# A change to a kernel

A Trainium2 kernel in raw Bass. Each change is traced through the code before it is run; then its result is given, and at the end why.

## The inputs

From the reference program:

~~~python
D_MODEL = 1024
BATCH = 1
SEQ = 256
DEPTH = 2
N_HEADS = 8
N_KV_HEADS = 2
HEAD_DIM = 128
Q_GROUP = N_HEADS // N_KV_HEADS
WINDOW = 128
BLOCK = 128
ROPE_THETA = 500000.0
ROPE_DIM = HEAD_DIM // 4
D_RNN = D_MODEL
N_RNN_BLOCKS = 4
RNN_BLOCK_W = D_RNN // N_RNN_BLOCKS
RNN_CONV_W = 4
RG_C = 8.0
D_FF = 3 * D_MODEL
FFN_CONV_W = 3
D_PLE = 256
LN_EPS = 1e-5
DN_ALPHA = (2 * DEPTH) ** 0.25
DN_BETA = (8 * DEPTH) ** -0.25
Q_WIDTH = N_HEADS * HEAD_DIM
KV_WIDTH = N_KV_HEADS * HEAD_DIM
IN_SIZES = (Q_WIDTH, KV_WIDTH, KV_WIDTH, D_RNN, D_RNN, D_MODEL, D_MODEL)
D_IN = sum(IN_SIZES)
kernel_name = "hybrid_swa_rglru_bidir_encoder"
_drawn_inputs = setup_inputs
def setup_inputs(seed: int = 0) -> dict:
    key = jax.random.key(seed)
    ks = jax.random.split(key, 32)
    f32 = jnp.float32
    L = DEPTH
    def nrm(k, shape, scale):
        return jax.random.normal(k, shape, f32) * scale
    rad = jax.random.uniform(ks[10], (L, 2, D_RNN), f32, 0.9, 0.999)
    return {
        "x": jax.random.normal(ks[0], (BATCH, SEQ, D_MODEL), f32),
        "p": jax.random.normal(ks[1], (DEPTH, BATCH, SEQ, D_PLE), f32),
        "ln_in_g": 1.0 + nrm(ks[2], (D_MODEL,), 0.02),
        "ln_in_b": nrm(ks[3], (D_MODEL,), 0.02),
        "w_in": nrm(ks[4], (L, D_MODEL, D_IN), D_MODEL ** -0.5),
        "attn_sink": nrm(ks[5], (L, N_HEADS), 0.5),
        "rnn_conv_w": nrm(ks[6], (L, 2, RNN_CONV_W, D_RNN), RNN_CONV_W ** -0.5),
        "rnn_conv_b": nrm(ks[7], (L, 2, D_RNN), 0.02),
        "rg_w_a": nrm(ks[8], (L, 2, N_RNN_BLOCKS, RNN_BLOCK_W, RNN_BLOCK_W), RNN_BLOCK_W ** -0.5),
        "rg_b_a": nrm(ks[9], (L, 2, D_RNN), 0.02),
        "rg_w_x": nrm(ks[11], (L, 2, N_RNN_BLOCKS, RNN_BLOCK_W, RNN_BLOCK_W), RNN_BLOCK_W ** -0.5),
        "rg_b_x": nrm(ks[12], (L, 2, D_RNN), 0.02),
        "rg_lambda": jnp.log(rad) - jnp.log1p(-rad),
        "w_proj_attn": nrm(ks[13], (L, Q_WIDTH, D_MODEL), Q_WIDTH ** -0.5),
        "w_proj_rnn": nrm(ks[14], (L, D_RNN, D_MODEL), D_RNN ** -0.5),
        "w_out": nrm(ks[15], (L, D_MODEL, D_MODEL), DN_BETA * D_MODEL ** -0.5),
        "ln1_g": 1.0 + nrm(ks[16], (L, D_MODEL), 0.02),
        "ln1_b": nrm(ks[17], (L, D_MODEL), 0.02),
        "w_up": nrm(ks[18], (L, D_MODEL, 2 * D_FF), D_MODEL ** -0.5),
        "ffn_conv_w": nrm(ks[19], (L, FFN_CONV_W, D_FF), FFN_CONV_W ** -0.5),
        "ffn_conv_b": nrm(ks[20], (L, D_FF), 0.02),
        "w_down": nrm(ks[21], (L, D_FF, D_MODEL), DN_BETA * D_FF ** -0.5),
        "w_ple": nrm(ks[22], (L, D_PLE, D_MODEL), DN_BETA * D_PLE ** -0.5),
        "w_ple_gate": nrm(ks[23], (L, D_MODEL, D_MODEL), D_MODEL ** -0.5),
        "ln2_g": 1.0 + nrm(ks[24], (L, D_MODEL), 0.02),
        "ln2_b": nrm(ks[25], (L, D_MODEL), 0.02),
    }
def setup_inputs(seed=0):
    import zlib
    import numpy as np
    out = dict(_drawn_inputs(seed))
    spreads = {}
    factors = {'ln_in_g': 2.684,
     'attn_sink': 64.0,
     'rnn_conv_b': 5.351,
     'rg_b_a': 41.678,
     'rg_b_x': 31.023,
     'ffn_conv_b': 8.0,
     'ln_in_b': 4.951}
    for name, (base, spread) in spreads.items():
        noise = np.random.default_rng([zlib.crc32(name.encode()), seed]).standard_normal(out[name].shape)
        drawn = base * np.exp(spread * noise) if base else spread * noise
        out[name] = __import__('jax').numpy.asarray(drawn.astype(out[name].dtype))
    for name, factor in factors.items():
        out[name] = (out[name] * factor).astype(out[name].dtype)
    return out
~~~

## The kernel

This version passes the check below. Parts that the changes do not touch are left out, as marked.

~~~python
from contextlib import ExitStack
import numpy as np
import concourse.bass as bass
from concourse import mybir
F32 = mybir.dt.float32
F32R = mybir.dt.float32r
I32 = mybir.dt.int32
ALU = mybir.AluOpType
ACT = mybir.ActivationFunctionType
AX_X = mybir.AxisListType.X
P = 128
DEPTH, SEQ, D = 2, 256, 1024
HEADS, KV_HEADS, HEAD_DIM = 8, 2, 128
GROUP = HEADS // KV_HEADS
# ... lines 15 to 20 left out
KT = D // P
# ... lines 22 to 28 left out
LN_EPS = 1e-5
# ... lines 30 to 39 left out
UNITS = {
# ... lines 41 to 71 left out
W_SLOTS = 5
STATE_HOME, RNN_HOME = W_SLOTS, W_SLOTS + 1
HOMES = W_SLOTS + 2
# ... lines 75 to 83 left out
    at = n - ITEM[l, "q0", 0]
# ... lines 85 to 91 left out
HOME, FORMER, LOADED = [], [], []
# ... lines 93 to 160 left out
QK_PAIRS = (4, 0, 1, 2, 3)
GROUPS = 2 * RNN_BLOCKS // 2
ROUNDS = KV_HEADS * TT
LAST_PIECES = ((0, 512), (512, 768), (768, 1024))
# ... lines 165 to 170 stand in the diff
    rope_step=6, qk_turned=5, qk_ready=5,
    scores=ROUNDS, soft_step=6 * ROUNDS, exp_done=5 * ROUNDS, probs=ROUNDS, probs_turned=ROUNDS,
    probs_back=ROUNDS, mixed=ROUNDS, attn_hi=ROUNDS, attn_ready=ROUNDS,
    param_step=16, param_exp=1, conv_base=8, conv_step=48, rin_hi=8, rin_ready=8,
    decay=16, pair_ready=8, m2_done=8, gated=8, root=GROUPS, rg_step=3 * GROUPS, scanned=GROUPS,
# ... lines 176 to 180 left out
def hybrid_encoder(nc, a, out):
    with ExitStack() as ctx:
        def sb(name, shape, dt=F32):
            return ctx.enter_context(nc.sbuf_tensor("sb_" + name, shape, dt))
        def sem(name):
            return ctx.enter_context(nc.semaphore(name))
# ... lines 187 to 192 left out
        w_lo, at = sb_at("w_lo", [P, W_SLOTS, 2048], F32R)
        raw = again("raw", [P, W_SLOTS, 2048], F32, at)
        x_both = sb("x_both", [P, KT, 2, SEQ], F32R)
        x_hi, x_lo = x_both[:, :, 0, :], x_both[:, :, 1, :]
        a_hi = sb("a_hi", [P, KT, SEQ], F32R)
        a_lo = sb("a_lo", [P, KT, SEQ], F32R)
        r_hi = sb("r_hi", [P, KT, SEQ], F32R)
        r_lo, at = sb_at("r_lo", [P, KT, SEQ], F32R)
        r_raw = again("r_raw", [P, KT * SEQ], F32, at)
        h = sb("h", [P, TT, D])
        lnp = sb("lnp", [P, 2, D])
        qk, at = sb_at("qk", [P, TT, QK_HEADS, HEAD_DIM])
        v_hi = again("v_hi", [P, TT, KV_HEADS, HEAD_DIM], F32R, at + 4 * KT * SEQ)
        v, at = sb_at("v", [P, TT, KV_HEADS, HEAD_DIM])
        v_lo = again("v_lo", [P, TT, KV_HEADS, HEAD_DIM], F32R, at)
        qkT, at = sb_at("qkT", [P, QK_HEADS, SEQ], F32R)
# ... lines 209 to 212 left out
        hb, at = sb_at("hb", [P, KT, SEQ])
# ... lines 214 to 217 left out
        soft = sb("soft", [P, GROUP, SEQ])
        pT, at = sb_at("pT", [P, TT, GROUP, P])
        p_hi = again("p_hi", [P, TT, GROUP, P], F32R, at)
        scan_in, at = sb_at("scan_in", [P, 2, 4, SEQ])
# ... lines 222 to 243 left out
        raw_at = [raw[:, i] for i in range(W_SLOTS)] + [whole(hb[:, :, :]), r_raw[:, :]]
        hi_at = [w_hi[:, i] for i in range(W_SLOTS)] + [scan_hi[:, :], whole(r_hi[:, :, :])]
        lo_at = [w_lo[:, i] for i in range(W_SLOTS)] + [hb_lo[:, :], whole(r_lo[:, :, :])]
        masks = sb("masks", [P, 2, P])
        ident = sb("ident", [P, P])
        st = sb("st", [P, TT, 4, 6])
        mv = sb("mv", [P, TT, 8])
# ... lines 251 to 253 left out
        s_raw = [sem(f"raw_loaded{i}") for i in range(HOMES)]
        s_emptied = [sem(f"bank_emptied{i}") for i in range(4)]
        s_split = sem("split")
        s_hi_part = sem("hi_part")
        s_products = sem("products")
        s_ln_step = sem("ln_step")
        s_ln_norm = sem("ln_norm")
        s_x_turned = sem("x_turned")
        s_x_hi = sem("x_hi")
# ... lines 263 to 289 left out
        s_root = sem("root")
# ... lines 291 to 306 left out
        s_f_ready = sem("f_ready")
        s_added = sem("added")
        s_ple_step = sem("ple_step")
# ... lines 310 to 315 stand in the diff
        s_small = sem("rnn_params_loaded")
        s_ffnp = sem("ffn_params_loaded")
        s_p = sem("p_loaded")
        s_const = sem("constants")
# ... lines 320 to 325 left out
        def value(name, l, count):
            return l * PER[name] + count + BASE.get(name, 0)
# ... lines 328 to 342 left out
        def first_norm_bank(row, c):
            return bank_of(0, f"q{c}", 1) if row else misc[:, 2 + c, :]
        def qk_lo_of(pair):
            first = 2 * pair
            if first < HEADS:
                return a_lo[:, first:first + 2, :]
# ... lines 349 to 355 stand in the diff
            def item_source(n):
                l, name, part = ITEMS[n]
                kind, src, first = UNITS[name]
# ... lines 359 to 369 left out
            def load_item(n):
                former = FORMER[n]
                if former == "state":
                    sp.wait_ge(s_rnn_ready, value("rnn_ready", ITEMS[n][0], 2))
                elif former == "rnn":
                    sp.wait_ge(s_products, PRODUCT[ITEMS[n][0], "pr1", 1])
                elif former is not None:
                    sp.wait_ge(s_products, last_product(former))
                home = HOME[n]
                parts = item_source(n)
                step = item_size(n) // len(parts)
                for i, src in enumerate(parts):
                    dst = raw_at[home][:, i * step:(i + 1) * step].rearrange("p (k n) -> p k n", k=src.shape[1])
                    sp.dma_start(dst, src).then_inc(s_raw[home], 16)
            def load_norm(l, n):
                if n == 0:
                    sp.wait_ge(s_ln_norm, value("ln_norm", l, 0))
# ... lines 387 to 401 stand in the diff
                for n in range(head + 1, head + 3):
                    load_item(n)
                sp.wait_ge(s_rnn_ready, value("rnn_ready", l, 0))
                sp.dma_start(rnnp[:], a["rnnp"][bass.ds(l, 1)].rearrange("a p d k c -> p (a d) k c")
                             ).then_inc(s_small, 16)
                sp.dma_start(sink[:], a["attn_sink"][bass.ds(l, 1)].to_broadcast((P, HEADS))).then_inc(s_small, 16)
                for n in range(head + 3, ITEM[l, "gr0", 0]):
                    load_item(n)
                sp.wait_ge(s_f_ready, value("f_ready", l, 0))
                sp.dma_start(ffnp[:], a["ffnp"][bass.ds(l, 1)].rearrange("a p k c -> p (a k) c")
# ... lines 412 to 415 left out
                sp.dma_start(p_in, a["p"][bass.ds(l, 1), 0].rearrange("a (t q) c -> q (a t) c", q=P)
# ... lines 417 to 419 left out
            sp.wait_ge(s_ln_norm, value("ln_norm", DEPTH, 0))
            sp.dma_start(lnp[:], a["ln"][2 * DEPTH:2 * DEPTH + 1].to_broadcast((P, 2, D))).then_inc(s_lnp, 16)
            for t in range(TT):
                for i, (begin, end) in enumerate(LAST_PIECES):
                    sp.wait_ge(s_last_ready, len(LAST_PIECES) * t + i + 1)
                    sp.dma_start(out[0, t * P:(t + 1) * P, begin:end], h[:, t, begin:end]).then_inc(s_out, 16)
# ... lines 426 to 435 stand in the diff
                                    base=0, pattern=[[-1, P]], channel_multiplier=1).then_inc(s_const, 1)
            nc.gpsimd.affine_select(out=masks[:, 1, :], in_=masks[:, 1, :], compare_op=ALU.is_ge, fill=MASKED,
                                    base=0, pattern=[[1, P]], channel_multiplier=-1).then_inc(s_const, 1)
        @block.tensor
        def _(pe):
# ... lines 441 to 444 left out
            def weights(l, name, part):
                n = ITEM[l, name, part]
                pe.wait_ge(s_split, n + 1)
                return hi_at[HOME[n]], lo_at[HOME[n]]
            def token_part(l, name, hh, t, left):
# ... lines 450 to 452 left out
                for k in range(4):
                    kk = 4 * hh + k
                    cols = slice(512 * k, 512 * k + 512)
# ... lines 456 to 569 left out
                            pe.wait_ge(s_f_ready, value("f_ready", l, 2 * LAST + 2))
                        down_part(l, LAST, 1, t, [c]).then_inc(s_products, 1)
                        if (t, c) == (1, 0) and l + 1 < DEPTH:
                            turn_h(l + 1, 0, 0, [1])
# ... lines 574 to 581 stand in the diff
                if first:
                    pe.wait_ge(s_emptied[RING[l, name, t][0]], free(l, name, t))
                if x is x_hi:
                    pe.wait_ge(s_x_hi, value("x_hi", l, ready))
                else:
                    x_ready(l, ready)
# ... lines 588 to 596 stand in the diff
                    last = nc.tensor.matmul(bank_of(l, name, t), x_hi[:, 4 * hh + k, t * P:(t + 1) * P],
# ... lines 598 to 618 stand in the diff
                    high_passes(l, "q1", 1, t, 2 + 2 * t)
                for name in ("q0", "q1"):
                    low_pass(l, name, 0, 0)
                    low_pass(l, name, 0, 1).then_inc(s_products, 1)
                    low_pass(l, name, 1, 0).then_inc(s_products, 1)
                    low_pass(l, name, 1, 1).then_inc(s_products, 1)
            def query_units(l):
                x = (x_hi, x_lo)
                x_ready(l, 1)
                token_part(l, "q0", 0, 0, x)
                x_ready(l, 2)
                token_part(l, "q0", 1, 0, x).then_inc(s_products, 1)
                turn_h(l, 0, 1, [0])
                token_part(l, "q1", 0, 0, x)
                turn_h(l, 0, 1, [1])
                x_ready(l, 3)
                token_part(l, "q0", 0, 1, x).then_inc(s_products, 1)
                x_ready(l, 4)
                token_part(l, "q0", 1, 1, x).then_inc(s_products, 1)
                token_part(l, "q1", 0, 1, x).then_inc(s_products, 1)
                for t in range(TT):
                    token_part(l, "q1", 1, t, x).then_inc(s_products, 1)
# ... lines 641 to 646 left out
            def turn_h(l, norm, t, halves=(0, 1)):
                for c in halves:
                    pe.wait_ge(s_ln_norm, value("ln_norm", l, 2 * (TT * norm + t) + c + 1))
# ... lines 650 to 663 left out
            def scores(l, r):
# ... lines 665 to 672 left out
                for i in range(GROUP):
                    head = GROUP * g + i
                    last = three(misc[:, i // 2, SEQ * (i % 2):SEQ * (i % 2 + 1)],
                                 [x[:, head, b * P:(b + 1) * P] for x in (qkT, a_lo)], keys, True, True)
                last.then_inc(s_scores, 1)
            def turn_probs(l, r):
# ... lines 679 to 683 left out
                for kb in range(TT):
                    for i in range(GROUP):
                        last = turn(misc[:, 2 + kb, i * P:(i + 1) * P], soft[:, i, kb * P:(kb + 1) * P])
                last.then_inc(s_probs_turned, 1)
            def mix_values(l, r):
                pe.wait_ge(s_v_ready, value("v_ready", l, 1))
                pe.wait_ge(s_probs_lo, value("probs_lo", l, r + 1))
                for kb in range(TT):
                    last = three(misc[:, 2, :], [x[:, kb, r // TT, :] for x in (v_hi, v_lo)],
# ... lines 693 to 700 stand in the diff
                rnn = (r_hi, r_lo)
                if l == 0:
                    first_query_units(l)
# ... lines 704 to 706 left out
                for i, name in enumerate(WITH_BLOCK):
                    half = feature_half if UNITS[name][0] == "feature" else mixer_token_half
                    half(l, name, 0)
# ... lines 710 to 714 left out
                    half(l, name, 1)
# ... lines 716 to 775 left out
                last_down_units(l)
        @block.scalar
        def _(act):
# ... lines 779 to 790 stand in the diff
                    split[0] += 1
            def x_parts(l, count, banks, scale):
                for i, (t, c) in enumerate(banks):
                    act.wait_ge(s_x_turned, value("x_turned", l, count + i + 1))
                    nc.scalar.activation(x_hi[:, 4 * c:4 * c + 4, t * P:(t + 1) * P], misc[:, 2 * t + c, :].rearrange("p (k t) -> p k t", k=4), ACT.Copy,
                                         scale=scale).then_inc(s_x_hi, 1)
# ... lines 797 to 852 left out
            def root(l, g):
                act.wait_ge(s_m2_done, value("m2_done", l, 2 * g + 2))
                nc.scalar.activation(root_m[:, :, :], root_m[:, :, :], ACT.Sqrt, scale=0.25).then_inc(s_root, 1)
# ... lines 856 to 875 left out
            def take_second(l, j, unit, hh):
# ... lines 877 to 883 left out
                nc.scalar.copy(half_of(name)[:, hh], ring[:, pair:pair + 2, SEQ:2 * SEQ]).then_inc(s_taken, 1)
# ... lines 885 to 912 left out
            def unit_out(l, name):
                for t in range(TT):
                    if name in ("q0", "q1"):
                        i = int(name[1])
                        out_of(l, name, t, qk[:, t, 4 * i:4 * i + 4, :].rearrange("p h d -> p (h d)"), ACT.Copy)
                    elif name == "kv":
                        act.wait_ge(s_products, PRODUCT[l, "kv", t])
                        nc.scalar.copy(qk[:, t, HEADS:QK_HEADS, :].rearrange("p h d -> p (h d)"),
                                       bank_of(l, "kv", t)[:, 0:KV_WIDTH])
                        nc.scalar.copy(v[:, t].rearrange("p h d -> p (h d)"),
# ... lines 923 to 929 left out
                out_of(l, f"xr{unit}", hh, xT[:, at:at + 2, :].rearrange("p k s -> p (k s)"), ACT.Copy)
            def yr_out(l, unit, hh, func):
                at = 4 * unit + 2 * hh
# ... lines 933 to 950 stand in the diff
                    act.dma_start(rope[:], a["rope"]).then_inc(s_rope, 16)
                split_to(l, "q0", 1)
                unit_out(l, "q0")
                split_to(l, "q1", 0)
                act.wait_ge(s_param_step, value("param_step", l, 1))
                nc.scalar.activation(lam_t[:, 1], lam_t[:, 0], ACT.Exp).then_inc(s_param_exp, 1)
                split_to(l, "q1", 1)
                unit_out(l, "q1")
# ... lines 959 to 1063 left out
                if l + 1 < DEPTH:
                    split_to(l + 1, "q1", 0, 0)
            for t in range(TT):
                act.wait_ge(s_last_step, LAST_STEPS * t + 8)
                nc.scalar.activation(mv[:, t, 2:3], mv[:, t, 2:3], ACT.Sqrt).then_inc(s_last_root, 1)
        @block.vector
        def _(dve):
            def split_lo(n):
                home, size = HOME[n], item_size(n)
                dve.wait_ge(s_hi_part, n + 1)
                nc.vector.tensor_tensor(lo_at[home][:, 0:size], raw_at[home][:, 0:size],
                                        hi_at[home][:, 0:size].bitcast(F32), ALU.subtract).then_inc(s_split, 1)
            split = [0]
            def split_to(l, name, part, ahead=AHEAD):
                while split[0] <= min(ITEM[l, name, part] + ahead, len(ITEMS) - 1):
                    split_lo(split[0])
                    split[0] += 1
            def norm_step(l, n, t, k):
                dve.wait_ge(s_ln_step, value("ln_step", l, STATS_DONE[n][t] + k))
            def norm_stats(l, n, t, c):
                nc.vector.bn_stats(st[:, t, c, :], h[:, t, 512 * c:512 * c + 512]).then_inc(s_ln_step, 1)
# ... lines 1085 to 1090 stand in the diff
                nc.vector.bn_aggr(mv[:, t, 0:2], st[:, t, 0:2]).then_inc(s_ln_step, 1)
                norm_step(l, n, t, 1)
                mean, var = mv[:, t, 0:1], mv[:, t, 1:2]
                var_eps, nhalf, y, u = (mv[:, t, i:i + 1] for i in range(2, 6))
                nc.vector.tensor_scalar(var_eps, var, LN_EPS, None, ALU.add).then_inc(s_ln_step, 1)
                nc.vector.tensor_scalar(nhalf, var, LN_EPS, -0.5, ALU.add, ALU.mult).then_inc(s_ln_step, 1)
                norm_step(l, n, t, 2)
                nc.vector.tensor_scalar(y.bitcast(I32), var_eps.bitcast(I32), -0.5, RSQRT_MAGIC,
                                        ALU.mult, ALU.add).then_inc(s_ln_step, 1)
                for i in range(3):
                    norm_step(l, n, t, 4 + 2 * i)
                    nc.vector.scalar_tensor_tensor(out=u, in0=y, scalar=y, in1=nhalf, op0=ALU.mult,
                                                   op1=ALU.mult).then_inc(s_ln_step, 1)
                    norm_step(l, n, t, 5 + 2 * i)
                    nc.vector.scalar_tensor_tensor(out=y, in0=u, scalar=1.5, in1=y, op0=ALU.add,
                                                   op1=ALU.mult).then_inc(s_ln_step, 1)
            def norm_apply(l, n, t):
                mean, y = mv[:, t, 0:1], mv[:, t, 4:5]
# ... lines 1109 to 1126 stand in the diff
                        dve.wait_ge(s_ple_step, value("ple_step", l, 0))
                    dve.wait_ge(s_products, PRODUCT[l - 1, f"d{LAST}", (t, c)])
                    at = h[:, t, 512 * c:512 * c + 512]
                    nc.vector.tensor_tensor(at, at, misc[:, 2 * t + c, :], ALU.add).then_inc(s_added, 1)
                    dve.wait_ge(s_added, value("added", l - 1, 2 * t + c + 1))
                norm_stats(l, 0, t, c)
            def last_norm(t):
                def step(k):
                    dve.wait_ge(s_last_step, LAST_STEPS * t + k)
                if t == 0:
                    dve.wait_ge(s_ple_step, value("ple_step", DEPTH, 0))
                if t == 1:
                    dve.wait_ge(s_products, PRODUCT[DEPTH - 1, f"d{LAST - 1}", 1])
                    at = h[:, 1, 512:1024]
                    nc.vector.tensor_tensor(at, at, misc[:, 3, :], ALU.add).then_inc(s_last_columns, 1)
                for i, (begin, end) in enumerate(LAST_PIECES):
# ... lines 1143 to 1151 left out
                    nc.vector.tensor_tensor(at, at, bank, ALU.add).then_inc(s_last_step, 1)
                    step(2 * i + 1)
                    nc.vector.bn_stats(st[:, t, i, :], at).then_inc(s_last_step, 1)
                step(2 * len(LAST_PIECES))
                nc.vector.bn_aggr(mv[:, t, 0:2], st[:, t, 0:len(LAST_PIECES)]).then_inc(s_last_step, 1)
                step(7)
                mean, var = mv[:, t, 0:1], mv[:, t, 1:2]
                root, nhalf, y, u = (mv[:, t, i:i + 1] for i in range(2, 6))
                nc.vector.tensor_scalar(root, var, LN_EPS, None, ALU.add).then_inc(s_last_step, 1)
                nc.vector.tensor_scalar(nhalf, var, LN_EPS, -0.5, ALU.add, ALU.mult).then_inc(s_last_step, 1)
                dve.wait_ge(s_lnp, 32 * DEPTH)
                def centred(c):
                    at = slice(512 * c, 512 * c + 512)
                    nc.vector.scalar_tensor_tensor(out=h[:, t, at], in0=h[:, t, at], scalar=mean, in1=lnp[:, 0, at],
                                                   op0=ALU.subtract, op1=ALU.mult).then_inc(s_last_step, 1)
                centred(0)
                dve.wait_ge(s_last_root, t + 1)
                nc.vector.reciprocal(y, root).then_inc(s_last_step, 1)
# ... lines 1170 to 1177 left out
                for begin, end in LAST_PIECES:
                    nc.vector.scalar_tensor_tensor(out=h[:, t, begin:end], in0=h[:, t, begin:end], scalar=y,
                                                   in1=lnp[:, 1, begin:end], op0=ALU.mult,
                                                   op1=ALU.add).then_inc(s_last_ready, 1)
            def x_parts(l, count, banks, scale):
                for i, (t, c) in enumerate(banks):
                    dve.wait_ge(s_x_hi, value("x_hi", l, count + i + 1))
                    nc.vector.scalar_tensor_tensor(
                        out=x_lo[:, 4 * c:4 * c + 4, t * P:(t + 1) * P],
                        in0=misc[:, 2 * t + c, :].rearrange("p (k t) -> p k t", k=4), scalar=scale,
                        in1=x_hi[:, 4 * c:4 * c + 4, t * P:(t + 1) * P].bitcast(F32),
                        op0=ALU.mult, op1=ALU.subtract).then_inc(s_x_ready, 1)
            def params(l):
# ... lines 1191 to 1200 left out
                nc.vector.tensor_scalar(z2, e, 2.0, None, ALU.add).then_inc(s_param_step, 1)
                dve.wait_ge(s_param_step, value("param_step", l, 3))
                nc.vector.reciprocal(z2, z2).then_inc(s_param_step, 1)
# ... lines 1204 to 1217 left out
                nc.vector.scalar_tensor_tensor(out=coef[:, 1], in0=poly, scalar=-8.0, in1=low, op0=ALU.mult,
                                               op1=ALU.add).then_inc(s_param_step, 1)
                dve.wait_ge(s_param_step, value("param_step", l, 15))
                nc.vector.tensor_scalar(coef[:, 0], coef[:, 1], -1.0, None, ALU.mult).then_inc(s_param_step, 1)
            def rotate(l):
# ... lines 1223 to 1229 left out
                nc.vector.tensor_tensor(x1, rope_t[0][:, 0], rope_t[0][:, 1], ALU.subtract).then_inc(s_rope_step, 1)
                nc.vector.tensor_tensor(x2, rope_t[1][:, 0], rope_t[1][:, 1], ALU.add).then_inc(s_rope_step, 1)
            def qk_lo(l, steps):
                for i in steps:
                    dve.wait_ge(s_qk_ready, value("qk_ready", l, i + 1))
                    pair = QK_PAIRS[i]
                    nc.vector.tensor_tensor(qk_lo_of(pair), misc[:, min(i, 3), :].rearrange("p (h s) -> p h s", h=2),
                                            qkT[:, 2 * pair:2 * pair + 2, :].bitcast(F32),
                                            ALU.subtract).then_inc(s_qk_lo_ready, 1)
            def softmax_max(l, r):
# ... lines 1240 to 1244 left out
                nc.vector.tensor_tensor(other, other, mask, ALU.add).then_inc(s_soft_step, 1)
# ... lines 1246 to 1264 left out
            def v_low(l):
                dve.wait_ge(s_v_hi, value("v_hi", l, 1))
                nc.vector.tensor_tensor(v_lo[:, :, :, :].rearrange("p t h d -> p (t h d)"),
                                        v[:, :, :, :].rearrange("p t h d -> p (t h d)"),
                                        v_hi[:, :, :, :].rearrange("p t h d -> p (t h d)").bitcast(F32),
                                        ALU.subtract).then_inc(s_v_ready, 1)
            def probs_low(l, r):
# ... lines 1272 to 1274 left out
                nc.vector.tensor_tensor(p_lo[:, :, :, :].rearrange("p a g t -> p (a g t)"),
                                        misc[:, 2:4, :].rearrange("p a n -> p (a n)"),
                                        p_hi[:, :, :, :].rearrange("p a g t -> p (a g t)").bitcast(F32),
                                        ALU.subtract).then_inc(s_probs_lo, 1)
            def attn_out(l, r):
# ... lines 1280 to 1282 left out
                nc.vector.tensor_tensor(a_lo[at], misc[:, 2, :].rearrange("p (i t) -> p i t", i=GROUP), a_hi[at].bitcast(F32),
                                        ALU.subtract).then_inc(s_attn_ready, 1)
            def conv(l, i):
                direction, b = divmod(i, RNN_BLOCKS)
                dve.wait_ge(s_conv_base, value("conv_base", l, i + 1))
                for k in range(1, CONV_W):
                    for j in range(2):
# ... lines 1290 to 1294 left out
                        nc.vector.scalar_tensor_tensor(
                            out=xc[:, i % 2, j, to], in0=xT[:, ft, frm], scalar=rnnp[:, direction, ft, k:k + 1],
                            in1=xc[:, i % 2, j, to], op0=ALU.mult, op1=ALU.add).then_inc(s_conv_step, 1)
            def conv_lo(l, i):
                b = i % RNN_BLOCKS
                dve.wait_ge(s_rin_hi, value("rin_hi", l, i + 1))
                nc.vector.tensor_tensor(r_lo[:, 2 * b:2 * b + 2, :], xc[:, i % 2], r_hi[:, 2 * b:2 * b + 2, :].bitcast(F32),
                                        ALU.subtract).then_inc(s_rin_ready, 1)
            def gate_input(l, i):
# ... lines 1304 to 1307 left out
                nc.vector.scalar_tensor_tensor(out=state[:, 2 * b:2 * b + 2, :], in0=tx[:, i % 2], scalar=1.0,
                                               in1=xc[:, i % 2], op0=ALU.add, op1=ALU.mult).then_inc(s_gated, 1)
# ... lines 1310 to 1314 left out
            def scan(l, g):
# ... lines 1316 to 1318 left out
                dve.wait_ge(s_root, value("root", l, g + 1))
# ... lines 1320 to 1328 left out
                nc.vector.tensor_tensor_scan(flat, decays, flat, 0.0, ALU.mult, ALU.add).then_inc(s_scanned, 1)
            def rnn_out(l, c):
                at = slice(4 * c, 4 * c + 4)
                dve.wait_ge(s_scanned, value("scanned", l, 3 + c))
                nc.vector.tensor_tensor(hf[:, at, :], hf[:, at, :], hb[:, at, :], ALU.add).then_inc(s_rnn_step, 1)
# ... lines 1334 to 1339 left out
            def rnn_lo(l, c):
                at = slice(4 * c, 4 * c + 4)
                dve.wait_ge(s_rnn_hi, value("rnn_hi", l, c + 1))
                nc.vector.tensor_tensor(r_lo[:, at, :], hf[:, at, :], r_hi[:, at, :].bitcast(F32),
                                        ALU.subtract).then_inc(s_rnn_ready, 1)
# ... lines 1345 to 1350 left out
            def merge_second(l, j, unit, hh):
# ... lines 1352 to 1354 left out
                for d in range(2):
                    key = (l, name, (hh, d))
                    nc.vector.tensor_tensor(both[:, d, :], both[:, d, :], bank_of(*key)[:, 0:SEQ], ALU.add).then_inc(
# ... lines 1358 to 1362 left out
            def outer_taps(l, j, hh):
# ... lines 1364 to 1366 left out
                for d in range(2):
                    ft = 4 * j + 2 * hh + d
                    nc.vector.scalar_tensor_tensor(
                        out=c[:, d, 1:SEQ], in0=gate[:, d, 0:SEQ - 1], scalar=ffnp[:, ft, 0:1],
                        in1=c[:, d, 1:SEQ], op0=ALU.mult, op1=ALU.add).then_inc(s_tap_step, 1)
                for d in range(2):
                    ft = 4 * j + 2 * hh + d
                    dve.wait_ge(s_tap_step, value("tap_step", l, 6 * j + 3 * hh + d + 1))
                    last = nc.vector.scalar_tensor_tensor(
                        out=c[:, d, 0:SEQ - 1], in0=gate[:, d, 1:SEQ], scalar=ffnp[:, ft, 2:3],
                        in1=c[:, d, 0:SEQ - 1], op0=ALU.mult, op1=ALU.add)
# ... lines 1378 to 1383 left out
            def hidden_lo(l, j, hh):
                dve.wait_ge(s_f_hi, value("f_hi", l, 2 * j + hh + 1))
                at = slice(4 * (j % 2) + 2 * hh, 4 * (j % 2) + 2 * hh + 2)
                nc.vector.tensor_tensor(a_lo[:, at, :], tmp[:, hh + 2 * (j % 2)], a_hi[:, at, :].bitcast(F32),
                                        ALU.subtract).then_inc(s_f_ready, 1)
            def out_proj(l, c, t):
# ... lines 1390 to 1392 left out
                nc.vector.scalar_tensor_tensor(out=at, in0=at, scalar=ALPHA, in1=bank_of(*key), op0=ALU.mult,
                                               op1=ALU.add).then_inc(s_emptied[RING[key][0]], 1)
            for begin, count in ((s_ln_norm, 1), (s_rnn_ready, 1), (s_f_ready, 1),
                                 (s_gated, 1), (s_m2_done, 1), (s_scanned, 1), *((s, 1) for s in s_emptied)):
# ... lines 1397 to 1413 stand in the diff
                    add_ffn(l, 1, 1)
                    norm_rest(l, 0, 1)
                x_parts(l, 2, [(1, 0), (1, 1)], 1.0)
                split_to(l, "q0", 1)
                params(l)
                split_to(l, "q1", 0)
                split_to(l, "q1", 1)
# ... lines 1421 to 1472 left out
                for c in range(2):
# ... lines 1474 to 1479 left out
                    for t in range(TT):
                        at = (slice(None), t, slice(512 * c, 512 * c + 512))
                        nc.vector.tensor_tensor(ga[at], ga[at], gr[at], ALU.add).then_inc(s_merge, 1)
# ... lines 1483 to 1486 left out
                nc.vector.tensor_tensor(whole(a_lo[:, 0:2, :]), misc[:, 1, :], whole(a_hi[:, 0:2, :]).bitcast(F32),
                                        ALU.subtract).then_inc(s_p_ready, 1)
# ... lines 1489 to 1510 left out
                for j in range(FF_GROUPS):
# ... lines 1512 to 1526 left out
                    if j == 1:
# ... lines 1528 to 1530 left out
                        nc.vector.scalar_tensor_tensor(out=flat, in0=gr.rearrange("p t n -> p (t n)"), scalar=1.0,
                                                       in1=flat, op0=ALU.add, op1=ALU.mult).then_inc(s_ple_step, 1)
                    if j == 2:
# ... lines 1534 to 1536 left out
                        nc.vector.scalar_tensor_tensor(out=h_flat, in0=h_flat, scalar=ALPHA, in1=flat, op0=ALU.mult,
                                                       op1=ALU.add).then_inc(s_ple_step, 1)
# ... lines 1539 to 1577 left out
~~~

## The check

Each version is built for the chip and then run in the instruction-level simulator with its race detector on. The run must end, and the outputs must be finite and agree with the reference within bounds. A version can fail by a data race, a semaphore race, a deadlock, NaN or inf, wrong values, a read of memory that it has not written, or a refusal by the build. The simulator fills memory that was never written with NaN and refuses most reads of bytes that still belong to an earlier tile.

## Change 1, to the kernel above

~~~diff
--- before.py
+++ after.py
@@ -165,6 +165,7 @@
 LAST_STEPS = 14
 LN_REST = 12
 LN_STEPS = 2 + LN_REST
+FIRST_MISSING = LN_STEPS - 10
 STATS_DONE = ((2, LN_STEPS + 2), (2 * LN_STEPS + 2, 3 * LN_STEPS + 2))
 PER = dict(
     qk_lo_ready=5, probs_lo=ROUNDS, v_ready=1, v_hi=1, ln_step=2 * TT * LN_STEPS, ln_norm=4 * TT, x_turned=3 * 4, x_hi=3 * 4, x_ready=3 * 4,
@@ -310,6 +311,11 @@
         s_h = [sem(f"h_loaded{t}") for t in range(TT)]
         s_lnp = sem("lnp_loaded")
         s_ln_row = sem("first_ln_row_loaded")
+        s_ln_hi = sem("first_ln_rows_hi")
+        s_ln_lo = sem("first_ln_rows_lo")
+        s_pick = sem("first_ln_row_picks")
+        s_first_root = sem("first_norm_root")
+        s_h_first = sem("h_loaded_first_half")
         s_ln_spread = sem("first_ln_spread")
         s_raw_first = sem("first_raw_half_loaded")
         s_hi_first = sem("first_hi_half")
@@ -349,7 +355,11 @@
             return a_hi[:, 0:HEADS, :].rearrange("p (g i) s -> p g i s", g=KV_HEADS)[:, :, 0, :]
         def wide_half(j, name, hh):
             return 4 * j + 2 * "gv".index(name[0]) + hh + 1
-        ones = soft[0:1, 0, 0:P]
+        ln_rows = lnp[0:4, 0, 0:512]
+        ln_hi = a_hi[0:4, 0:2, :].rearrange("p k s -> p (k s)")
+        ln_lo = a_lo[0:4, 0:2, :].rearrange("p k s -> p (k s)")
+        pick = a_hi[0:4, 2:4, :].rearrange("p k s -> p (k s)")
+        pick_f32 = soft[0:4, 0:2, :].rearrange("p g s -> p (g s)")
         block = ctx.enter_context(nc.Block())
         @block.sync
         def _(sp):
@@ -387,15 +397,15 @@
                 else:
                     sp.wait_ge(s_rnn_ready, value("rnn_ready", l, 2))
                 sp.dma_start(lnp[:], a["ln"][bass.ds(2 * l + n, 1)].to_broadcast((P, 2, D))).then_inc(s_lnp, 16)
-            sp.dma_start(h[:, 0, :], a["x"][0, 0:P, :]).then_inc(s_h[0], 16)
+            sp.dma_start(h[:, 0, 0:512], a["x"][0, 0:P, 0:512]).then_inc(s_h_first, 16)
+            sp.dma_start(h[:, 0, 512:D], a["x"][0, 0:P, 512:D]).then_inc(s_h[0], 16)
             for l in range(DEPTH):
                 head = ITEM[l, "q0", 0]
                 if l == 0:
                     for i, signal in enumerate((s_raw_first, s_raw[HOME[0]])):
                         dst = raw_at[HOME[0]][:, 1024 * i:1024 * i + 1024].rearrange("p (k n) -> p k n", k=2)
                         sp.dma_start(dst, item_source(0)[0][:, 2 * i:2 * i + 2]).then_inc(signal, 16)
-                        if i == 0:
-                            sp.dma_start(h[:, 1, :], a["x"][0, P:SEQ, :]).then_inc(s_h[1], 16)
+                    sp.dma_start(h[:, 1, :], a["x"][0, P:SEQ, :]).then_inc(s_h[1], 16)
                 else:
                     load_item(head)
                     load_norm(l, 0)
@@ -426,10 +436,13 @@
             sp.wait_ge(s_out, 16 * TT * len(LAST_PIECES))
         @block.gpsimd
         def _(pool):
-            nc.gpsimd.memset(ones, 1.0).then_inc(s_const, 1)
+            nc.gpsimd.memset(mv[:, 1, 7:8], 1.0).then_inc(s_const, 1)
+            nc.gpsimd.memset(pick_f32, 0.0).then_inc(s_const, 1)
             nc.gpsimd.memset(ident[:], 0.0).then_inc(s_const, 1)
             nc.gpsimd.memset(masks[:], 0.0).then_inc(s_const, 1)
-            pool.wait_ge(s_const, 3)
+            pool.wait_ge(s_const, 4)
+            nc.gpsimd.affine_select(out=pick_f32, in_=pick_f32, compare_op=ALU.not_equal, fill=1.0, base=0,
+                                    pattern=[[-1, 4], [0, P]], channel_multiplier=1).then_inc(s_const, 1)
             nc.gpsimd.affine_select(out=ident[:], in_=ident[:], compare_op=ALU.not_equal, fill=1.0, base=0,
                                     pattern=[[-1, P]], channel_multiplier=1).then_inc(s_const, 1)
             nc.gpsimd.affine_select(out=masks[:, 0, :], in_=masks[:, 0, :], compare_op=ALU.is_ge, fill=MASKED,
@@ -574,8 +587,8 @@
             def high_pass(l, name, hh, t, ready, x, ks=range(4)):
                 n = ITEM[l, name, hh]
                 hi = hi_at[HOME[n]]
-                if n == 0 and ks[-1] < 2:
-                    pe.wait_ge(s_hi_first, 1)
+                if l == 0 and n < 3 and ks[-1] < 2:
+                    pe.wait_ge(s_hi_first, n + 1)
                 else:
                     pe.wait_ge(s_hi_part, n + 1)
                 first = hh == 0 and x is x_hi and ks[0] == 0
@@ -588,9 +601,9 @@
                 for k in ks:
                     nc.tensor.matmul(bank_of(l, name, t), x[:, 4 * hh + k, t * P:(t + 1) * P],
                                      hi[:, 512 * k:512 * k + 512], start=first and k == ks[0], stop=False)
-            def high_passes(l, name, hh, t, ready):
-                high_pass(l, name, hh, t, ready, x_hi)
-                high_pass(l, name, hh, t, ready, x_lo)
+            def high_passes(l, name, hh, t, ready, ks=range(4)):
+                high_pass(l, name, hh, t, ready, x_hi, ks)
+                high_pass(l, name, hh, t, ready, x_lo, ks)
             def low_pass(l, name, hh, t):
                 hi, lo = weights(l, name, hh)
                 for k in range(4):
@@ -598,21 +611,31 @@
                                             lo[:, 512 * k:512 * k + 512], start=False, stop=hh == 1 and k == 3)
                 return last
             def spread_first_norm():
-                pe.wait_ge(s_ln_row, 16)
+                pe.wait_ge(s_pick, 1)
+                pe.wait_ge(s_ln_hi, 1)
                 for c in range(2):
                     for row in range(2):
-                        nc.tensor.matmul(first_norm_bank(row, c), ones, lnp[0:1, row, 512 * c:512 * c + 512],
-                                         start=True, stop=True).then_inc(s_ln_spread, 1)
+                        i = 2 * row + c
+                        nc.tensor.matmul(first_norm_bank(row, c), pick[:, P * i:P * i + P], ln_hi,
+                                         start=True, stop=False)
+                    if c == 0:
+                        pe.wait_ge(s_ln_lo, 1)
+                    for row in range(2):
+                        i = 2 * row + c
+                        nc.tensor.matmul(first_norm_bank(row, c), pick[:, P * i:P * i + P], ln_lo,
+                                         start=False, stop=True).then_inc(s_ln_spread, 1)
             def first_query_units(l):
                 turn_h(l, 0, 0)
                 high_pass(l, "q0", 0, 0, 1, x_hi, range(0, 2))
                 high_pass(l, "q0", 0, 0, 1, x_hi, range(2, 4))
                 high_pass(l, "q0", 0, 0, 1, x_lo)
-                high_passes(l, "q0", 1, 0, 2)
+                high_passes(l, "q0", 1, 0, 2, range(0, 2))
+                high_passes(l, "q0", 1, 0, 2, range(2, 4))
                 turn_h(l, 0, 1, [0])
-                high_passes(l, "q1", 0, 0, 1)
+                high_passes(l, "q1", 0, 0, 1, range(0, 2))
                 turn_h(l, 0, 1, [1])
                 high_passes(l, "q0", 0, 1, 3)
+                high_passes(l, "q1", 0, 0, 1, range(2, 4))
                 high_passes(l, "q1", 0, 1, 3)
                 high_passes(l, "q0", 1, 1, 4)
                 for t in range(TT):
@@ -693,8 +716,8 @@
                                  [p_hi[:, kb, :, :], p_lo[:, kb, :, :]], kb == 0, kb == TT - 1)
                 last.then_inc(s_mixed, 1)
             pe.sem_inc(s_p_turned, BASE["p_turned"])
-            pe.wait_ge(s_const, 6)
             spread_first_norm()
+            pe.wait_ge(s_const, 8)
             for l in range(DEPTH):
                 x = (x_hi, x_lo)
                 attn = (a_hi, a_lo)
@@ -779,12 +802,22 @@
             def split_hi(n):
                 home, size = HOME[n], item_size(n)
                 act.wait_ge(s_raw[home], LOADED[n])
-                at = slice(1024 if n == 0 else 0, size)
-                nc.scalar.copy(hi_at[home][:, at], raw_at[home][:, at]).then_inc(s_hi_part, 1)
-            def split_first_half():
-                act.wait_ge(s_raw_first, 16)
-                nc.scalar.copy(hi_at[HOME[0]][:, 0:1024], raw_at[HOME[0]][:, 0:1024]).then_inc(s_hi_first, 1)
+                nc.scalar.copy(hi_at[home][:, 0:size], raw_at[home][:, 0:size]).then_inc(s_hi_part, 1)
             split = [0]
+            def split_half(half):
+                n = split[0]
+                home = HOME[n]
+                at = slice(1024 * half, 1024 * half + 1024)
+                if n == 0 and half == 0:
+                    act.wait_ge(s_raw_first, 16)
+                else:
+                    act.wait_ge(s_raw[home], LOADED[n])
+                signal = s_hi_part if half else s_hi_first
+                nc.scalar.copy(hi_at[home][:, at], raw_at[home][:, at]).then_inc(signal, 1)
+                split[0] += half
+            def split_in_halves():
+                split_half(0)
+                split_half(1)
             def split_to(l, name, part, ahead=AHEAD):
                 while split[0] <= min(ITEM[l, name, part] + ahead, len(ITEMS) - 1):
                     split_hi(split[0])
@@ -933,18 +966,26 @@
                 out_of(l, f"yr{unit}", hh, yg[:, at:at + 2, :].rearrange("p k s -> p (k s)"), func)
             def pg_out(l, c, t):
                 out_of(l, f"pg{c}", t, gr[:, t, 512 * c:512 * c + 512], ACT.Tanh, 0.5)
-            act.dma_start(lnp[0:1], a["ln"][0:1]).then_inc(s_ln_row, 16)
+            act.dma_start(ln_rows, a["ln"][0].rearrange("i (c n) -> (i c) n", c=2)).then_inc(s_ln_row, 16)
+            act.wait_ge(s_const, 1)
+            nc.scalar.activation(mv[:, 1, 7:8], mv[:, 1, 7:8], ACT.Sqrt)
+            act.wait_ge(s_const, 5)
+            nc.scalar.copy(pick, pick_f32).then_inc(s_pick, 1)
+            act.wait_ge(s_ln_row, 16)
+            nc.scalar.copy(ln_hi, ln_rows).then_inc(s_ln_hi, 1)
+            act.wait_ge(s_ln_step, value("ln_step", 0, 4))
+            nc.scalar.activation(mv[:, 0, 2:3], mv[:, 0, 2:3], ACT.Sqrt).then_inc(s_first_root, 1)
             for l in range(DEPTH):
                 if l == 0:
-                    split_first_half()
-                    split_to(l, "q0", 0, 0)
+                    split_in_halves()
                 x_parts(l, 0, [(0, 0)], 1.0)
-                if l == 0:
-                    split_to(l, "q0", 1, 0)
                 x_parts(l, 1, [(0, 1)], 1.0)
                 if l == 0:
-                    split_to(l, "q1", 0, 0)
+                    split_in_halves()
+                    split_half(0)
                 x_parts(l, 2, [(1, 0)], 1.0)
+                if l == 0:
+                    split_half(1)
                 x_parts(l, 3, [(1, 1)], 1.0)
                 if l == 0:
                     split_to(l, "q1", 1, 0)
@@ -1085,6 +1126,43 @@
             def norm_rest(l, n, t):
                 norm_root(l, n, t)
                 norm_apply(l, n, t)
+            def first_rows_low():
+                dve.wait_ge(s_ln_hi, 1)
+                nc.vector.tensor_tensor(ln_lo, ln_rows, ln_hi.bitcast(F32), ALU.subtract).then_inc(s_ln_lo, 1)
+            def first_norm():
+                def step(k):
+                    dve.wait_ge(s_ln_step, value("ln_step", 0, k))
+                step(2)
+                nc.vector.memset(mv[:, 0, 6:7], 0.0)
+                nc.vector.bn_aggr(mv[:, 0, 0:2], st[:, 0, 0:2]).then_inc(s_ln_step, 1)
+                step(3)
+                mean, var = mv[:, 0, 0:1], mv[:, 0, 1:2]
+                root, nhalf, y, u = (mv[:, 0, i:i + 1] for i in range(2, 6))
+                nc.vector.tensor_scalar(root, var, LN_EPS, None, ALU.add).then_inc(s_ln_step, 1)
+                nc.vector.tensor_scalar(nhalf, var, LN_EPS, -0.5, ALU.add, ALU.mult).then_inc(s_ln_step, 1)
+                def centred(c):
+                    at = slice(512 * c, 512 * c + 512)
+                    dve.wait_ge(s_ln_spread, 2 * c + 1)
+                    nc.vector.scalar_tensor_tensor(out=h[:, 0, at], in0=h[:, 0, at], scalar=mean,
+                                                   in1=first_norm_bank(0, c), op0=ALU.subtract,
+                                                   op1=ALU.mult).then_inc(s_ln_step, 1)
+                centred(0)
+                dve.wait_ge(s_first_root, 1)
+                nc.vector.reciprocal(y, root).then_inc(s_ln_step, 1)
+                centred(1)
+                step(7)
+                nc.vector.scalar_tensor_tensor(out=u, in0=y, scalar=y, in1=nhalf, op0=ALU.mult,
+                                               op1=ALU.mult).then_inc(s_ln_step, 1)
+                step(9)
+                nc.vector.scalar_tensor_tensor(out=y, in0=u, scalar=1.5, in1=y, op0=ALU.add,
+                                               op1=ALU.mult).then_inc(s_ln_step, FIRST_MISSING + 1)
+                step(LN_STEPS)
+                for c in range(2):
+                    at = slice(512 * c, 512 * c + 512)
+                    dve.wait_ge(s_ln_spread, 2 * c + 2)
+                    nc.vector.scalar_tensor_tensor(out=h[:, 0, at], in0=h[:, 0, at], scalar=y,
+                                                   in1=first_norm_bank(1, c), op0=ALU.mult,
+                                                   op1=ALU.add).then_inc(s_ln_norm, 1)
             def norm_root(l, n, t):
                 norm_step(l, n, t, 0)
                 nc.vector.memset(mv[:, t, 6:7], 0.0)
@@ -1109,18 +1187,22 @@
                 for c in range(2):
                     at = slice(512 * c, 512 * c + 512)
                     if (l, n) == (0, 0):
-                        dve.wait_ge(s_ln_spread, 2 * c + 2)
+                        dve.wait_ge(s_ln_spread, 2 * c + 1)
                         gain, offset = first_norm_bank(0, c), first_norm_bank(1, c)
                     else:
                         dve.wait_ge(s_lnp, 32 * l + 16 * n)
                         gain, offset = lnp[:, 0, at], lnp[:, 1, at]
                     nc.vector.scalar_tensor_tensor(out=h[:, t, at], in0=h[:, t, at], scalar=mean, in1=gain,
                                                    op0=ALU.subtract, op1=ALU.mult).then_inc(s_ln_step, 1)
+                    if (l, n) == (0, 0):
+                        dve.wait_ge(s_ln_spread, 2 * c + 2)
                     norm_step(l, n, t, 11 + c)
                     nc.vector.scalar_tensor_tensor(out=h[:, t, at], in0=h[:, t, at], scalar=y, in1=offset,
                                                    op0=ALU.mult, op1=ALU.add).then_inc(s_ln_norm, 1)
             def add_ffn(l, t, c):
-                if c == 0:
+                if l == 0 and t == 0:
+                    dve.wait_ge(s_h[0] if c else s_h_first, 16)
+                elif c == 0:
                     dve.wait_ge(s_h[t], 16)
                 if l:
                     if (t, c) == (0, 0):
@@ -1397,17 +1479,20 @@
                 dve.sem_inc(begin, count)
             dve.sem_inc(s_ple_step, 1)
             for l in range(DEPTH):
+                if l == 0:
+                    first_rows_low()
                 add_ffn(l, 0, 0)
                 add_ffn(l, 0, 1)
-                norm_rest(l, 0, 0)
                 if l == 0:
+                    first_norm()
                     add_ffn(l, 1, 0)
+                    x_parts(l, 0, [(0, 0)], 1.0)
                     add_ffn(l, 1, 1)
-                    x_parts(l, 0, [(0, 0)], 1.0)
                     norm_root(l, 0, 1)
                     x_parts(l, 1, [(0, 1)], 1.0)
                     norm_apply(l, 0, 1)
                 else:
+                    norm_rest(l, 0, 0)
                     x_parts(l, 0, [(0, 0)], 1.0)
                     add_ffn(l, 1, 0)
                     x_parts(l, 1, [(0, 1)], 1.0)
~~~

### Trace

1. Hunks in order:
 - Constant `FIRST_MISSING = 14 - 10 = 4`.
 - Five new semaphores: `s_ln_hi`, `s_ln_lo`, `s_pick`, `s_first_root`, `s_h_first`.
 - `ones` goes; `ln_rows` (`lnp`), `ln_hi` and `pick` (`a_hi`), `ln_lo` (`a_lo`) and `pick_f32` (`soft`) come, all on partitions 0 to 3.
 - SP: row block 0 of `h` loads in two halves, and `h[:, 1]` loads after both raw halves.
 - Pool: four memsets and four selects; `s_const` reaches 8.
 - PE: `high_pass` uses `s_hi_first` for items 0 to 2; `high_passes` takes `ks`; `spread_first_norm` sums two passes; the q1 order changes; the constants wait becomes 8.
 - ACT: `split_half`, the preamble and the new split order.
 - DVE: `first_rows_low`, `first_norm`, moved spread waits, changed `s_h` waits and call order.

2. Row load. `a["ln"][0].rearrange("i (c n) -> (i c) n", c=2)` turns [2, 1024] into [4, 512], row index 2*row + c. The destination `lnp[0:4, 0, 0:512]` is [4, 512]. ACT waits `s_ln_row` 16 before reading it. DVE reads it after `s_ln_hi`, which ACT raises after that wait, so the DMA is ordered before DVE too. Later whole-`lnp` loads wait on `s_rnn_ready` or `s_ln_norm`, long after these reads.

3. Pool counts. The memsets give 1 to 4, `pool.wait_ge(s_const, 4)` covers them all, then pick 5, ident 6, masks 7 and 8. Does ACT's wait of 1 really mean the `mv` memset? That memset is first on the queue, and the Trainium skill's PSUM page calls the GpSimd queue strict FIFO. Its GPSIMD page warns that cores are not held back between instructions, but an instruction signals only when all eight cores have finished. A core runs its own shares in order, so a later instruction cannot finish on all cores before an earlier one. Waits 1 and 5 therefore name the intended producers, and all increments come from one engine. PE waits for 8 before the first turn, which uses `ident`.

4. The pick values. The affine value is p − i over pattern `[[-1, 4], [0, P]]`, 512 elements. `not_equal` keeps the 0 where p ≠ i and fills 1.0 where p = i. Block i of 128 columns is therefore one on row i only. The out operand is flat [4, 512] while the pattern has two dims of the same total; the element order agrees. Whether the builder demands equal dims is not shown, so a small build risk remains.

5. ACT preamble. `mv[:, 1, 7:8]` is 1.0 before the Sqrt, and no printed line reads it afterwards. `pick` and `ln_hi` are float32r outputs written by ACT from fp32, the same form as the weight splits. `ln_lo` is a float32r output of a DVE subtract. The matmul thus takes float32r on both sides, stationary [4, 128], moving [4, 512], one bank out. One times hi plus one times lo reproduces the row closely.

6. Spread order. c = 0: hi to `misc[2]` and to the q0/1 bank, then lo to each, counts 1 and 2. c = 1: counts 3 and 4. The hi pass has `start=True`, the lo pass `start=False` in the same bank; four banks are distinct, so no open group is cleared. `centred(c)` waits 2c + 1 and the offset pass 2c + 2: exactly the last write to each bank. While DVE reads `misc[2]`, PE is in another bank, so no collision. `norm_apply` has its gain wait at 2c + 1 and its offset wait before the offset read.

7. `first_norm` counting:
 - `step(2)` after two `bn_stats`.
 - aggr 3, root 4, nhalf 5, `centred(0)` 6, reciprocal 7, `centred(1)` 8, u 9, y adds 5, giving 14.
 - `step(7)` covers the reciprocal and nhalf; `step(9)` covers u; `step(LN_STEPS)` covers y and both centred halves.
 - Block 1 stats give 16, which is `STATS_DONE[0][1]`. Layer total stays 56.
 The increment of 5 hangs on a vector instruction. The Trainium skill's overview says compute semaphores go by 1, and the printed compute instructions all use 1. `sem_inc` takes larger counts, but it is a separate instruction. This may be a recommended convention or an encoding limit; it stays the largest build risk. It opens no semaphore race: all increments of `s_ln_step` come from DVE.

8. Root exchange. ACT waits 4, the root write, then takes Sqrt in place on `mv[:, 0, 2:3]`. DVE meanwhile writes column 3 from the variance, and waits `s_first_root` before the reciprocal. One Newton step follows: u = −0.5·v·y², y = (u + 1.5)·y. From a Sqrt within tens of ULP that is ample.

9. Can the ACT wait on `s_ln_step` close a cycle? DVE needs `s_ln_hi` (raised earlier by ACT), `s_h_first` and `s_h[0]` (SP, no waits before). Root needs nothing else. PE's spread needs `s_pick`, `s_ln_hi`, `s_ln_lo`, all before that point. No cycle.

10. Split counts. Items 0, 1, 2: `split_half(0)` raises `s_hi_first` to 1, 2, 3; `split_half(1)` raises `s_hi_part` to 1, 2, 3 and advances `split[0]`. `split_to(l, "q1", 1, 0)` continues at item 3. PE waits n + 1 on each. DVE's `split_lo` waits only `s_hi_part`; ACT is strict FIFO, so the first half is complete by then. Item 0 half 0 waits `s_raw_first`, half 1 the slot's semaphore, matching the two SP loads.

11. PE order against ACT and DVE. After block 0 turns, q0/0 needs item 0; q0/1 needs item 1, split after `x_parts` 0 and 1. `turn_h(l, 0, 1, [0])` needs `norm_apply` half 0, after DVE's two x_lo parts. q1/0 over ks 0–1 needs `s_hi_first` 3, raised before ACT waits for the block 1 turn. ks 2–3 comes after both turns, and `split_half(1)` follows ACT's third part, which needs only turn [0]. Everything advances.

12. Bank reuse. Does q1/1 overwrite offset 1 before block 1 reads it? PE has passed `turn_h(l, 0, 1, [1])`, which waits `s_ln_norm` 5, before `high_passes(l, "q1", 0, 1, 3)`. Closed. `misc[2]` and `misc[3]` are turned into only after the matching norm half. For q1/0, `start` is set only for x_hi at k = 0; later ks accumulate.

13. `h` loading. Block 0 half 0 waits `s_h_first`, half 1 `s_h[0]`; block 1 half 0 waits `s_h[1]` and half 1 follows on the same queue. `centred(0)` touches columns 0–511 after `step(2)`, so both halves are present.

14. Scratch reuse of `a_hi`, `a_lo` and `soft`. Their later writers follow q/k work, which follows `s_ln_norm`, which follows spread 4, PE's last read. `soft` is last read by the pick copy, before `s_pick`.

15. The orderings, counts and values close. Riskiest new access is DVE's reading of the spread banks, closed by `dve.wait_ge(s_ln_spread, 2 * c + 1)` and `2 * c + 2`. Remaining doubt is the increment of 5 and the two-dim select pattern, both for the build. The forecast is a pass.

Verdict before the run: it passes the check (chance of passing: 82 in 100).

### Result

The version passed the check.

## Why change 1 passed

A near version failed with a data race:

~~~text
RaceCondition: Single-core race (core 0)
WRITE(sb_masks) without proper synchronization with prior op READ(sb_masks) which is Activation instruction #2, but this WRITE is only synchronized with Activation instructions through #0.
Prior Instruction I-6253 : ACT Activation wait:S[constants]>=3 out=[dt.float32@sb_mv_set+15:[[16, 128], [1, 1]]] in=[dt.float32@sb_masks_set:[[256, 128], [1, 1]], 0, 1, 0] func=ActivationFunctionType.Sqrt 
[cut]
~~~

From that version to this one:

~~~diff
--- before.py
+++ after.py
@@ -437,8 +437,9 @@
         @block.gpsimd
         def _(pool):
+            nc.gpsimd.memset(mv[:, 1, 7:8], 1.0).then_inc(s_const, 1)
             nc.gpsimd.memset(pick_f32, 0.0).then_inc(s_const, 1)
             nc.gpsimd.memset(ident[:], 0.0).then_inc(s_const, 1)
             nc.gpsimd.memset(masks[:], 0.0).then_inc(s_const, 1)
-            pool.wait_ge(s_const, 3)
+            pool.wait_ge(s_const, 4)
             nc.gpsimd.affine_select(out=pick_f32, in_=pick_f32, compare_op=ALU.not_equal, fill=1.0, base=0,
                                     pattern=[[-1, 4], [0, P]], channel_multiplier=1).then_inc(s_const, 1)
@@ -717,5 +718,5 @@
             pe.sem_inc(s_p_turned, BASE["p_turned"])
             spread_first_norm()
-            pe.wait_ge(s_const, 7)
+            pe.wait_ge(s_const, 8)
             for l in range(DEPTH):
                 x = (x_hi, x_lo)
@@ -967,7 +968,7 @@
                 out_of(l, f"pg{c}", t, gr[:, t, 512 * c:512 * c + 512], ACT.Tanh, 0.5)
             act.dma_start(ln_rows, a["ln"][0].rearrange("i (c n) -> (i c) n", c=2)).then_inc(s_ln_row, 16)
-            act.wait_ge(s_const, 3)
-            nc.scalar.activation(mv[:, 1, 7:8], masks[:, 0, 0:1], ACT.Sqrt)
-            act.wait_ge(s_const, 4)
+            act.wait_ge(s_const, 1)
+            nc.scalar.activation(mv[:, 1, 7:8], mv[:, 1, 7:8], ACT.Sqrt)
+            act.wait_ge(s_const, 5)
             nc.scalar.copy(pick, pick_f32).then_inc(s_pick, 1)
             act.wait_ge(s_ln_row, 16)
~~~

The easiest place to break is the early Sqrt on the scalar queue, whose result no printed line uses. Its input must be written before it and left alone by others until it finishes. Here `memset(mv[:, 1, 7:8], 1.0)` is first on the Pool queue, `act.wait_ge(s_const, 1)` precedes the Sqrt, and input and output are that same cell. No other printed line touches it: the norms use columns 0 to 6 of `mv`.

The near version read `masks[:, 0, 0:1]` after `s_const` 3. Its memsets gave 1 to 3, and Pool itself waited only for 3. The select writing `masks[:, 0, :]` could therefore run while ACT read column 0. The message names the read of `sb_masks` by I-6253, the Sqrt with `S[constants]>=3`, and a later write of `sb_masks` synchronised with ACT only through #0. The writing instruction is cut; likely it is that select. The write had no wait on the ACT read.

The rule, from the message, is that a write must be ordered after an earlier read by another engine. The private cell removes the later writer. Its memset moves the counts, so Pool waits for 4 and the `pick` copy for 5. No run shows the chip.

The trace in hindsight. Steps 3 and 5 decided the Sqrt: the first count is the `mv` memset, and no printed line reads the result later. They asked about the producer and later readers, not about a later writer, which is what failed in the near version. Step 15 ranked the spread banks riskiest instead; their counts 1 to 4 do close. Recounted: 9 + 5 = 14, 14 + 2 = 16, 2 × 2 × 14 = 56.

The result settles both build doubts for this check: the increment of 5 and the two-dim select pattern were accepted. It does not settle whether a compute increment of 5 is sound on the chip, where the skill's overview gives 1; not run.

To carry over. When a dummy instruction is added early on one engine, check for later writers of its input on other engines as well as for its producer; a write after that read needs an order, or the input needs a cell of its own.
